# A change to a kernel

A Trainium2 kernel in raw Bass. Each change is traced through the code before it is run; then its result is given, and at the end why.

## The inputs

From the reference program:

~~~python
D_MODEL = 1024
BATCH = 1
SEQ = 256
DEPTH = 2
HEAD_DIM = 64
ROPE_THETA = 10000.0
EPS = 1e-6
SWA_WIDTH = D_MODEL // 2
SWA_Q_HEADS = SWA_WIDTH // HEAD_DIM
SWA_KV_HEADS = SWA_Q_HEADS // 4
SWA_GROUP = SWA_Q_HEADS // SWA_KV_HEADS
WINDOW = 128
BLOCK = 128
DIFF_V_DIM = 2 * HEAD_DIM
DIFF_WIDTH = D_MODEL - SWA_WIDTH
DIFF_HEADS = DIFF_WIDTH // DIFF_V_DIM
MIX_WIDTH = SWA_WIDTH + DIFF_WIDTH
COL_QA = SWA_Q_HEADS * HEAD_DIM
COL_KA = SWA_KV_HEADS * HEAD_DIM
COL_VA = SWA_KV_HEADS * HEAD_DIM
COL_QD = DIFF_HEADS * 2 * HEAD_DIM
COL_KD = DIFF_HEADS * 2 * HEAD_DIM
COL_VD = DIFF_HEADS * DIFF_V_DIM
IN_COLS = COL_QA + COL_KA + COL_VA + COL_QD + COL_KD + COL_VD
SPLITS = [COL_QA, COL_QA + COL_KA, COL_QA + COL_KA + COL_VA,
          COL_QA + COL_KA + COL_VA + COL_QD,
          COL_QA + COL_KA + COL_VA + COL_QD + COL_KD]
D_FF = 3584
N_EXPERTS = 8
TOP_K = 2
MOE_ROWS = 256
N_DENSE = (DEPTH + 1) // 2
N_MOE = DEPTH // 2
N_MOD = 6
def setup_inputs(seed: int = 0) -> dict:
    key = jax.random.key(seed)
    ks = jax.random.split(key, 24)
    f32 = jnp.float32
    nrm = lambda k, shape, s: jax.random.normal(k, shape, f32) * s
    D, F, E = D_MODEL, D_FF, N_EXPERTS
    return {
        "x": nrm(ks[0], (BATCH, SEQ, D), 1.0),
        "c": nrm(ks[1], (BATCH, D), 1.0),
        "positions": jnp.broadcast_to(jnp.arange(SEQ, dtype=jnp.int32)[None, :], (BATCH, SEQ)),
        "ada_w": nrm(ks[2], (DEPTH, D, N_MOD * D), D ** -0.5),
        "ada_b": nrm(ks[3], (DEPTH, N_MOD * D), 0.02),
        "norm_mix_g": 1.0 + nrm(ks[4], (DEPTH, D), 0.02),
        "norm_ffn_g": 1.0 + nrm(ks[5], (DEPTH, D), 0.02),
        "w_in": nrm(ks[6], (DEPTH, D, IN_COLS), D ** -0.5),
        "w_out": nrm(ks[7], (DEPTH, MIX_WIDTH, D), MIX_WIDTH ** -0.5),
        "sink": nrm(ks[8], (DEPTH, SWA_Q_HEADS), 0.5),
        "lam_q1": nrm(ks[9], (DEPTH, HEAD_DIM), 0.1),
        "lam_k1": nrm(ks[10], (DEPTH, HEAD_DIM), 0.1),
        "lam_q2": nrm(ks[11], (DEPTH, HEAD_DIM), 0.1),
        "lam_k2": nrm(ks[12], (DEPTH, HEAD_DIM), 0.1),
        "subln_g": 1.0 + nrm(ks[13], (DEPTH, DIFF_V_DIM), 0.02),
        "ffn_w_gate": nrm(ks[14], (N_DENSE, D, F), D ** -0.5),
        "ffn_w_up": nrm(ks[15], (N_DENSE, D, F), D ** -0.5),
        "ffn_w_down": nrm(ks[16], (N_DENSE, F, D), F ** -0.5),
        "router_w": nrm(ks[17], (N_MOE, D, E), D ** -0.5),
        "moe_w_gate": nrm(ks[18], (N_MOE, E, D, F), D ** -0.5),
        "moe_w_up": nrm(ks[19], (N_MOE, E, D, F), D ** -0.5),
        "moe_w_down": nrm(ks[20], (N_MOE, E, F, D), F ** -0.5),
        "final_g": 1.0 + nrm(ks[21], (D,), 0.02),
    }
def setup_inputs(seed=0):
    import zlib
    import numpy as np
    out = dict(_drawn_inputs(seed))
    spreads = {}
    factors = {'norm_mix_g': 2.72,
     'sink': 64.0,
     'lam_q1': 4.274,
     'lam_q2': 2.974,
     'subln_g': 3.343,
     'final_g': 7.581}
    for name, (base, spread) in spreads.items():
        noise = np.random.default_rng([zlib.crc32(name.encode()), seed]).standard_normal(out[name].shape)
        drawn = base * np.exp(spread * noise) if base else spread * noise
        out[name] = __import__('jax').numpy.asarray(drawn.astype(out[name].dtype))
    for name, factor in factors.items():
        out[name] = (out[name] * factor).astype(out[name].dtype)
    return out
~~~

## The kernel

This version passes the check below. Parts that the changes do not touch are left out, as marked.

~~~python
import collections
import math
from contextlib import ExitStack
import numpy as np
import concourse.bass as bass
from concourse import mybir
ALU = mybir.AluOpType
ACT = mybir.ActivationFunctionType
AX_X = mybir.AxisListType.X
F32 = mybir.dt.float32
F32R = mybir.dt.float32r
I32 = mybir.dt.int32
U32 = mybir.dt.uint32
P = 128
D = 1024
SEQ = 256
DEPTH = 2
NT = SEQ // P
KD = D // P
HEAD = 64
# ... lines 21 to 30 left out
N_EXP = 8
# ... lines 32 to 55 left out
IN_ORDER = [(0, 0), (1, 0), (0, 1), (1, 1)] + [(c, t) for c in range(2, IN_CHUNKS) for t in range(NT)]
IN_BANK = [0, 1, 2, 3, 4, 5, 6, 7, 0, 1]
OUT_ORDER = [(0, 0), (1, 0), (0, 1), (1, 1)]
OUT_BANK = {(0, 0): 2, (1, 0): 4, (0, 1): 3, (1, 1): 5}
# ... lines 60 to 65 left out
NPH = 4
WIDE = (1024, 1024, 1024, 512)
HU = 256
GU_CHUNKS = (4, 4, 4, 2)
DOWN_CHUNKS = (2, 2, 2, 1)
RAWS = 9
# ... lines 72 to 79 stand in the diff
SLOT_BASE = [sum(SLOT_CAP[:s]) for s in range(N_EXP)]
# ... lines 81 to 104 stand in the diff
    for g, chunk in enumerate(chunk_order()):
        if g == ROWS_FROM:
            queue.remove(ROWS_BUF)
# ... lines 108 to 110 left out
        plan[chunk] = (g, b, loads[b], before[b])
        before[b] = g
    return plan, before[ROWS_BUF]
CHUNK_PLAN, ROWS_FREE = plan_chunks()
N_CHUNKS = len(CHUNK_PLAN)
OVER_ORDER = ([("gu", 0, i) for i in range(4)] + [("gu", 1, i) for i in range(4)] + [("down", 0, i) for i in range(2)]
              + [("gu", 2, i) for i in range(4)] + [("down", 1, i) for i in range(2)]
              + [("gu", 3, i) for i in range(2)] + [("down", 2, i) for i in range(2)] + [("down", 3, 0)])
OVER_CHUNKS = len(OVER_ORDER)
OVER_RING = 8
STORED = [16 * sum(STORES[c] for passes in SLOT_PASSES[:s] for c in passes) for s in range(N_EXP)]
LAST_BANK = (0, 2, 3, 4)
# ... lines 123 to 125 left out
def pair(i):
    return (i + 4) % 8
Signals = collections.namedtuple(
# ... lines 129 to 135 stand in the diff
        return 32 * CHUNK_PLAN[(chunk[0], self.s, *chunk[1:])][2]
    def used(self, *chunk):
# ... lines 138 to 144 stand in the diff
        p = OVER_ORDER.index(chunk)
        per = len(range(p % OVER_RING, OVER_CHUNKS, OVER_RING))
        return self.s * (32 * per) + 32 * (p // OVER_RING + 1)
    def used(self, *chunk):
        return self.s * OVER_CHUNKS + (OVER_ORDER.index(chunk) + 1)
# ... lines 150 to 169 left out
        for slot in SPARE:
            holder[slot] = ("parts", IN_BASE[layer] + IN_PARTS)
        one, two = (last + 1) % RING, (last + 2) % RING
        for slot, (of, n) in zip((one, two) + SPARE + (one, two, last, one), ADA_LATER[layer]):
# ... lines 174 to 184 left out
    for (of, n), slot in zip(ADA_DENSE, ADA_DENSE_SLOT):
# ... lines 186 to 189 left out
def build(nc, x_in, c_in, positions, inv_freq, ada_w, ada_b, mix_g, ffn_g, w_in, w_out, sink,
# ... lines 191 to 193 left out
    with ExitStack() as ctx:
# ... lines 195 to 199 left out
        def place(name, shape, dtype, at=None):
            words = int(np.prod(shape[1:]))
            size = words * 4
            return nc.alloc_sbuf_tensor_at(name, shape, dtype, offset=region(size) if at is None else at)
# ... lines 204 to 207 left out
        at = region(2 * CH * 4)
# ... lines 209 to 211 left out
        spare = {slot: raw[r] for slot, r in zip(SPARE, (3, 5))}
        yg = place("y_rows", [P, 2, NT, D], F32, at_raw + ROWS_BUF * CH * 4)
        qk = place("qk", [P, NT, QK_TILES * P], F32, at)
        qkT = place("qkT", [P, QK_TILES, SEQ], F32, at + NT * QK_TILES * P * 4)
        x = place("x", [P, NT, D], F32)
        xn = place("xn", [P, NT, D], F32)
# ... lines 218 to 225 stand in the diff
        m_sgX = place("m_sgX", [P, HU], F32, at + 2048)
        m_actX = place("m_actX", [P, HU], F32, at + 3072)
        maTX = place("m_actTX", [P, 2, P], F32, at + 4096)
        ysbX = place("ysbX", [P, HU], F32, at + 5120)
# ... lines 230 to 232 left out
        at = at_work = region(17 * 1024)
# ... lines 234 to 249 left out
        aTl = place("actT_lo", [P, 2, 2, P], F32R, at + 6144)
        m_sg = place("m_sg", [P, 4, HU], F32, at)
        m_act = place("m_act", [P, 4, HU], F32, at + 4 * HU * 4)
# ... lines 253 to 261 stand in the diff
        before = place("before", [P, P], F32)
        at_mask = region(NT * SEQ * 4)
        mask = place("mask", [P, NT, SEQ], F32, at_mask)
# ... lines 265 to 282 left out
        A = place("A", [P, DEPTH, 2, KD], F32)
# ... lines 284 to 310 left out
        dest_f = place("dest_f", [P, NT, 2], F32)
# ... lines 312 to 318 left out
        pickT = place("pickT", [P, NT, P], F32, at_mask)
# ... lines 320 to 325 left out
        count = over_gate("count", [P, N_EXP])
        key = over_gate("key", [P, N_EXP])
        above = over_gate("above", [P, N_EXP, N_EXP])
        order = over_gate("order", [P, N_EXP])
# ... lines 330 to 347 left out
        rel = over_gate("rel", [P, NT, 2])
# ... lines 349 to 355 left out
        ps = ctx.enter_context(nc.psum_tensor("ps", [P, 8, 512], F32))
# ... lines 357 to 361 left out
        bias_loaded, table_ready = sem("bias_loaded"), sem("table_ready")
# ... lines 363 to 386 left out
        y_last, y_got, y_early, half_sq = sem("y_last"), sem("y_got"), sem("y_early"), sem("half_sq")
# ... lines 388 to 390 left out
        main = signals("m_", m_loaded)
        over = signals("o_", [sem(f"o_loaded{i}") for i in range(OVER_RING)])
        pick_last, turned_pick, pick_copied, last_ps = (
            sem("pick_last"), sem("turned_pick"), sem("pick_copied"), sem("last_ps"))
# ... lines 395 to 427 left out
        def gu_view(t, n):
            return t[:].rearrange("p (k g n) -> p k g n", g=2, n=WIDE[n])
# ... lines 430 to 439 stand in the diff
        def turn_bank(i, one_bank):
            return ps[:, 6, (i % 2) * 2 * P:(i % 2) * 2 * P + 2 * P] if one_bank else ps[:, 6 + i % 2, 0:2 * P]
# ... lines 442 to 448 left out
        def copied(n, i):
# ... lines 450 to 480 left out
        def _(sp):
# ... lines 482 to 492 left out
            def load(name, dst, src):
                slot, holder, _ = plan[name]
                free(holder)
                sp.dma_start(dst, src).then_inc(w_loaded[slot], 16)
            def ada(chunks):
                for layer, n in chunks:
                    slot = plan[("ada", layer, n)][0]
# ... lines 500 to 513 left out
            def columns_in(layer):
                for c in range(IN_CHUNKS) if layer else range(2, IN_CHUNKS):
                    n = 512 if c < IN_CHUNKS - 1 else 256
                    slot = plan[("in", layer, c)][0]
                    load(("in", layer, c), W[:, slot, 0:KD * n].rearrange("p (k n) -> p k n", k=KD),
                         in_v[layer, :, :, 512 * c:512 * c + n])
            def columns_out(layer, c):
                slot = plan[("out", layer, c)][0]
# ... lines 522 to 573 left out
            def overflow():
                with sp.Fori(0, MAX_OVER) as o:
                    used = sp.value_load(table[0:1, 1, bass.ds(o, 1)], min_val=0, max_val=1)
                    with sp.If(used > 0):
                        e = sp.value_load(table[0:1, 0, bass.ds(o + N_EXP, 1)], min_val=0, max_val=N_EXP - 1)
                        z = OverSlot(o)
                        for p, (kind, n, i) in enumerate(OVER_ORDER):
                            if p < OVER_RING:
                                sp.wait_ge(main.used, ROWS_FROM)
                            else:
                                sp.wait_ge(over.used, z.used(*OVER_ORDER[p - OVER_RING]))
                            load_chunk(z, over, e, kind, n, i)
                        sp.wait_ge(over.used, z.used(*OVER_ORDER[-1]))
                        sp.wait_ge(over.stored, o * 80 + 64)
                        sp.dma_start(over_mark[0:1, :], inv_freq[0:1, 0:1]).then_inc(over.stored, 16)
# ... lines 589 to 690 left out
        def _(act):
# ... lines 692 to 697 left out
            def high(q, wslot, hslot, off, n, loaded, freed):
# ... lines 699 to 701 left out
                act.activation(halves(hslot)[0][:, off:off + n], W[:, wslot, off:off + n],
                               ACT.Copy).then_inc(hi_done, 1)
# ... lines 704 to 706 left out
            def square(n, i):
                done, first, step = ((x_loaded, 16 * NT, 0), (x_mixed, 2, 2), (x_ffn, 2, 2), (x_mixed, 6, 2))[n]
                t = tiles_of(n)[i]
                act.wait_ge(done, first + i * step)
                act.activation(xn[:, t, :], x[:, t, :], ACT.Square, accum_out=ssq[:, t:t + 1]).then_inc(sq_done, 1)
# ... lines 712 to 717 left out
            def turned_high(n, i):
# ... lines 719 to 721 left out
                else:
                    act.wait_ge(tr_copied, copied(n, i))
                    src = tmp_part(i)
                act.activation(token_part(hTh, i), src, ACT.Copy).then_inc(tr_hi, 1)
            def lead_turned_high(p):
                i = LEAD_UNITS[p]
                act.wait_ge(tr_copied, p + 1)
                act.activation(token_part(hTh, i), tmp_part(p), ACT.Copy).then_inc(tr_hi, 1)
            def lead_high(c, h):
                q, wslot, hslot, off, n, freed = list(straight_parts("in", 0, c))[h]
                act.wait_ge(half_loaded if h else w_loaded[2], 16 * c + 16)
                act.activation(halves(hslot)[0][:, off:off + n], W[:, wslot, off:off + n],
                               ACT.Copy).then_inc(hi_done, 1)
# ... lines 735 to 737 left out
            def attention(layer):
                for m in range(0, QK_TILES // 2, 2):
                    act.wait_ge(qkT_ps, 7 * layer + m + 1)
                    act.activation(qkT[:, 2 * m:2 * m + 2, :], ps[:, 2, :].rearrange("p (m n) -> p m n", m=2),
                                   ACT.Copy).then_inc(qkT_even, 1)
                for j in range(PAIRS + 2):
# ... lines 744 to 750 left out
                    if j >= 2:
                        for i in range(2 * j - 4, 2 * j - 2):
# ... lines 753 to 757 left out
                            act.activation(PT[:, par, 0:n, :], ps[:, 3, 0:n * P].rearrange("p (k n) -> p k n", k=n),
                                           ACT.Copy).then_inc(pt_done, 1)
# ... lines 760 to 775 left out
            def dense():
                base, nu = FF_BASE[0], 4
                part = lambda b, i: high_part(base, plan["dense"], b, i)
                def silu(b, i):
                    if i < nu - 1:
                        act.wait_ge(gu_ps, b * (nu - 1) + (i + 1))
                    else:
                        act.wait_ge(parts_used, b * PARTS + (base + 4))
                    act.activation(sg[:, i % 2, :], ps[:, 4 + i % 2, 0:HB], ACT.Silu).then_inc(silu_done, 1)
                def turned(b, i, one_bank):
                    act.wait_ge(at_ps, b * nu + (i + 1))
                    act.activation(aTh[:, i % 2, :, :], turn_bank(i, one_bank).rearrange("p (k n) -> p k n", k=2),
                                   ACT.Copy).then_inc(at_hi, 1)
# ... lines 789 to 826 left out
                n = SLOT_CAP[LAST]
                act.dma_start(y_rows[SLOT_BASE[LAST]:, :].rearrange("(s p) n -> p s n", p=n),
                              fing[0:n, :].unsqueeze(1).broadcast_to(
                                  [n, 1 + MAX_OVER * OVER_CAP // n, D])).then_inc(rows_filled, 16)
# ... lines 831 to 833 left out
                last()
            def silu(sig, z, n):
# ... lines 836 to 898 stand in the diff
                        store_rows(over, z, lambda r, n, cols: y_over[bass.ds(o, 1), r:r + n, cols].rearrange(
# ... lines 900 to 911 stand in the diff
            act.activation(cosF[:, :, 0, :], arg[:, 1], ACT.Sin).then_inc(sin_done, 1)
            act.activation(cosF[:, :, 1, :], arg[:, 1], ACT.Sin).then_inc(sin_done, 1)
# ... lines 914 to 944 left out
            act.activation(rwhl[:, :, 0, :], rw[:], ACT.Copy).then_inc(rw_hi, 1)
# ... lines 946 to 981 left out
        def _(dve):
            step = Count(dve_step)
            def then(instruction):
                dve.wait_ge(dve_step, step.mark(instruction))
# ... lines 986 to 1033 left out
            def columns():
                dve.wait_ge(vec_ps, 1)
                then(dve.tensor_copy(vcols[:], ps[:, 3, 0:VECS]))
                dve.tensor_copy(c_rep[:], vcols[:, 0:KD].unsqueeze(2).broadcast_to([P, KD, 32])).then_inc(vec_cols, 1)
            def mod_round(layer, r):
                dve.wait_ge(ada_used, ADA_CHUNKS * layer + 4 * r + 4)
                dve.wait_ge(bias_loaded, 192 if layer else 64)
                bank = 7 if (layer, r) == (1, 0) else 2
                dve.tensor_tensor(modrow[:, r, :], ps[:, bank, :], modrow[:, r, :], ALU.add).then_inc(mod_ready, 1)
            def lead_round(n):
                rows, block, cols = lead_block(n)
                s, a = LEAD[n]
                dve.wait_ge(ada_used, n + 1)
                dve.tensor_copy(block, rows).then_inc(mod_ready if n == 3 else lead_mod, 1)
# ... lines 1048 to 1124 left out
            def rope(layer, c, t):
# ... lines 1126 to 1135 left out
                bank = ps[:, IN_BANK[j], :]
# ... lines 1137 to 1162 left out
            def maxima(layer, j):
                u, par, q, m, t = PAIRS * layer + j, j % 2, j % 4, pair(2 * j), j // 4
                dve.wait_ge(s_ps, u + 1)
                rows = score_rows(par)
# ... lines 1167 to 1253 left out
            def dense():
                base, nu = FF_BASE[0], 4
                part = lambda b, i: low_part(base, b, i)
                def gated(b, i):
                    dve.wait_ge(silu_done, b * nu + (i + 1))
                    dve.tensor_tensor(act_sb[:, i % 2, :], sg[:, i % 2, :], ps[:, 4 + i % 2, HB:2 * HB],
                                      ALU.mult).then_inc(act_done, 1)
                def turned(b, i, one_bank):
# ... lines 1262 to 1314 left out
            def picks(pick_rel, n, between):
                for t in range(NT):
                    i = dve.tensor_scalar(pick[:, t, 0:n], iota_row[:, 0:n], pick_rel[:, t, 0:1], None, ALU.is_equal)
                between(i)
                for t in range(NT):
                    i = dve.scalar_tensor_tensor(out=pick[:, t, 0:n], in0=iota_row[:, 0:n],
# ... lines 1321 to 1367 stand in the diff
                        picks(over_rel, OVER_CAP, half_picked).then_inc(over.pick, 1)
                        dve.wait_ge(over.pick, o + 1)
                        dve.tensor_scalar(over_rel[:], over_rel[:], -float(OVER_CAP), None, ALU.add).then_inc(over_less, 1)
                        dve.wait_ge(over_less, o + 1)
                        for n in range(NPH):
                            gated(over, z, n)
                        dve.wait_ge(main.stored, STORED[LAST])
                        output_rows(over, z).then_inc(over.y, 1)
                        dve.wait_ge(over.stored, o * 80 + 80)
                        dve.memset(over_end[:], 0.0)
            def gates_of_rows():
                dve.wait_ge(gate_ff, 8 * 16 * DEPTH)
                for h in range(2):
                    rows = slice(HEAD * h, HEAD * h + HEAD)
                    dve.tensor_copy(gate2[rows, :], gate[rows, 1, 512 * h:512 * h + 512])
                for q in range(4):
                    rows = slice(32 * q, 32 * q + 32)
                    i = dve.tensor_copy(gateX[rows, :], gate[rows, 1, HU * q:HU * q + HU])
                then(i)
# ... lines 1387 to 1411 stand in the diff
                    for r in range(2):
                        then(dve.scalar_tensor_tensor(out=x[:, t, :], in0=yg[:, r, t, :], scalar=w_before[:, t, r:r + 1],
                                                      in1=x[:, t, :], op0=ALU.mult, op1=ALU.add))
            def last_slot():
                for i in range(2 * NT):
# ... lines 1417 to 1419 left out
                    dve.tensor_tensor(x[:, t, cols], x[:, t, cols], ps[:, LAST_BANK[i], :], ALU.add).then_inc(moe_done, 1)
# ... lines 1421 to 1454 left out
            def places():
# ... lines 1456 to 1465 left out
                i.then_inc(main.pick, 1)
            def shares():
                dve.wait_ge(gap_exp, 1)
                then(dve.tensor_scalar(den2[:], edl[:], 1.0, None, ALU.add))
                then(dve.reciprocal(w12[:, 0, :], den2[:]))
                then(dve.tensor_tensor(w12[:, 1, :], w12[:, 0, :], edl[:], ALU.mult))
            def rows_of_tokens():
# ... lines 1473 to 1511 left out
                dve.tensor_copy(dest[:], dest_f[:].rearrange("p t r -> p (t r)")).then_inc(dest_ready, 1)
            def expert_table():
# ... lines 1514 to 1527 left out
                dve.tensor_copy(table[:], tabf[:]).then_inc(table_ready, 1)
            def split_weights():
                then(dve.tensor_scalar(row_last[:], dest_f[:], -float(SLOT_BASE[LAST]), None, ALU.add))
                then(dve.tensor_scalar(in_last[:], row_last[:], -0.5, None, ALU.is_gt))
                then(dve.scalar_tensor_tensor(out=in_last[:], in0=row_last[:], scalar=SLOT_CAP[LAST] - 0.5,
                                              in1=in_last[:], op0=ALU.is_lt, op1=ALU.mult))
                then(dve.tensor_tensor(w_last[:], in_last[:], w12[:].rearrange("p r t -> p t r"), ALU.mult))
                then(dve.tensor_tensor(w_before[:], w12[:].rearrange("p r t -> p t r"), w_last[:], ALU.subtract))
                for r, to in enumerate((pickw, pickw2)):
                    for t in range(NT):
                        for h in range(2):
                            i = dve.tensor_scalar(to[:, t, HEAD * h:HEAD * h + HEAD], iota_row[:, 0:HEAD],
                                                  row_last[:, t, r:r + 1], w_last[:, t, r:r + 1],
                                                  ALU.is_equal, ALU.mult)
                then(i)
                dve.tensor_tensor(pickw[:], pickw[:], pickw2[:], ALU.add).then_inc(pick_last, 1)
# ... lines 1544 to 1657 left out
        def _(pe):
# ... lines 1659 to 1730 left out
            def project(kind, layer, c, t, ks=range(KD)):
# ... lines 1732 to 1735 left out
                bank = OUT_BANK[(c, t)] if kind == "out" else IN_BANK[IN_ORDER.index((c, t))]
# ... lines 1737 to 1752 left out
            def attention(layer):
# ... lines 1754 to 1765 left out
                def scores_of(j):
# ... lines 1767 to 1769 left out
                    for e in range(2):
                        m = pair(2 * j + e)
                        for h in range(2):
# ... lines 1773 to 1776 left out
                            rows = slice(HEAD * h, HEAD * h + HEAD)
# ... lines 1778 to 1790 left out
                def values(i):
# ... lines 1792 to 1795 left out
                    for h in range(2 if m < 4 else 1):
                        width = HEAD if m < 4 else P
                        col = (m // 2) * HEAD if m < 4 else P + (m - 4) * P
# ... lines 1799 to 1849 left out
            def down(i, ns, b, is_first, is_last=False):
# ... lines 1851 to 1937 left out
            def positions_of():
                pe.wait_ge(chosen_ready, 2)
                at = [slice(i * N_EXP, i * N_EXP + N_EXP) for i in range(3)]
                pe.matmul(ps[:, 5, at[0]], before[:], chosen[:, 0, :], start=True, stop=True)
                for i, first in ((1, ones), (2, ones)):
                    pe.matmul(ps[:, 5, at[i]], first[:], chosen[:, 0, :], start=True, stop=False)
# ... lines 1944 to 1955 stand in the diff
                per = CH // (2 * WIDE[n])
                parts = [(c, b) for b in range(2 if n < NPH - 1 else 1) for c in z.passes if c != "X"]
                parts += [("X", 0)] if "X" in z.passes else []
                for i in range(GU_CHUNKS[n]):
                    buffer = z.buffer("gu", n, i)
                    pe.wait_ge(sig.loaded[buffer], z.loaded("gu", n, i))
# ... lines 1962 to 1970 stand in the diff
                        w = WIDE[n] // 4 if c == "X" else HU
                        for kk in range(per):
                            k = per * i + kk
                            for q in range(4):
                                g, at32 = q // parts32, r + 32 * (q % parts32)
# ... lines 1976 to 1991 stand in the diff
                            m_act[:, 2 * (c == "B") + q // 2, (q % 2) * P:(q % 2) * P + P])
# ... lines 1993 to 2007 stand in the diff
                                stationary = maT[:, c == "B", 2 * i + j % 2, HEAD * (j // 2):HEAD * (j // 2) + HEAD]
                            elif n < NPH - 1:
                                stationary = maTX[:, q % 2, 32 * (q // 2):32 * (q // 2) + 32]
                            else:
# ... lines 2012 to 2054 stand in the diff
                        for n in range(1, NPH):
                            unit_sums(over, z, n)
                            down_sums(over, z, n - 1)
                            turn_units(over, z, n)
# ... lines 2059 to 2076 stand in the diff
            pe.transpose(ps[:, 3, 0:VECS], vecrows[:], ident[0:VECS, 0:VECS]).then_inc(vec_ps, 1)
            pe.wait_ge(vec_cols, 1)
            lead_chunk(0)
# ... lines 2080 to 2157 left out
~~~

## The check

Each version is built for the chip and then run in the instruction-level simulator with its race detector on. The run must end, and the outputs must be finite and agree with the reference within bounds. A version can fail by a data race, a semaphore race, a deadlock, NaN or inf, wrong values, a read of memory that it has not written, or a refusal by the build. The simulator fills memory that was never written with NaN and refuses most reads of bytes that still belong to an earlier tile. The race detector takes semaphore waits and drains, with what follows from them, as order. Queue order serves between TensorE's matmuls and transposes, except in the row-tile case below; on another engine it does not order a compute instruction's write after an earlier compute instruction's read, whatever the distance. It also counts as data races, when nothing orders them, two engines on one PSUM bank and 32-partition quadrant, reads included; two matmuls from different row tiles of one tiling mode into one bank and quadrant; and two Pool instructions in which different Q7 cores both read or both write the same 16 partitions, the cores being counted from each operand's start partition. A wait on an engine's compute instruction covers its earlier compute instructions. Most reads of SBUF or PSUM bytes last written under another tensor's name are refused, padding included.

## Change 1, to the kernel above

~~~diff
--- before.py
+++ after.py
@@ -72,8 +72,9 @@
 FIRST_USE = (0, 1, 3, 5, 2, 4, 6, 7, 8)
 ROWS_BUF = 8
 ROWS_FROM = 147
-SLOT_RANK = (0, 4, 5, 1, 6, 3, 2, 7)
-SLOT_PASSES = ("AX", "A", "A", "ABX", "A", "AX", "AB", "A")
+SLOT_RANK = (0, 1, 6, 3, 7, 2, 4, 5)
+SLOT_PASSES = ("A", "ABX", "X", "AX", "X", "AB", "A", "A")
+GROUPS = ((0,), (1, 2), (3, 4), (5, 6), (7,))
 OVER_PASSES = "AB"
 PASS_ROWS = {"A": 64, "B": 64, "X": 32}
 SLOT_CAP = [sum(PASS_ROWS[c] for c in passes) for passes in SLOT_PASSES]
@@ -81,24 +82,37 @@
 OVER_BASE = sum(SLOT_CAP)
 OVER_CAP = 128
 LAST = N_EXP - 1
-MOST = max(SLOT_CAP)
+GROUP_OF = [j for j, group in enumerate(GROUPS) for s in group]
+GROUP_CAP = [sum(SLOT_CAP[s] for s in group) for group in GROUPS]
+GROUP_BASE = [SLOT_BASE[group[0]] for group in GROUPS]
+MOST = max(GROUP_CAP)
+GROUP_AT = [0, max(GROUP_CAP[0::2])]
+ROWS_WIDE = GROUP_AT[1] + max(GROUP_CAP[1::2])
 UNIT_BANKS = {"A": (0, 1), "B": (2, 3), "X": (4,)}
-DOWN_BANK = {"A": 5, "B": 6, "X": 7}
 TURN_AT = {"A": 1, "B": 3, "X": 4}
 STORES = {"A": 2, "B": 2, "X": 4}
+DOWN_AT = ({"A": (5, 0)}, {"A": (5, 0), "B": (6, 0), "X": (7, 0)}, {"X": (7, HU)}, {"A": (5, 0), "X": (7, 0)},
+           {"X": (7, HU)}, {"A": (5, 0), "B": (6, 0)}, {"A": (7, 0)}, {"A": (5, 0)})
+SHARES_BANK = (2, 4)
+DOWN_FREE = (0, 1, 0, 2, 3, 4, 5, 6)
+OVER_DOWN_AT = {"A": (5, 0), "B": (6, 0)}
+GATHER_BANKS = ((2, 3, 6, 7), (0, 1, 2, 3), (0, 1, 2, 3), (4,))
+FIRST_GATHER = (2,)
+OVER_GATHER = (2, 3)
+STEPS = [(s, n) for group in GROUPS for n in range(NPH) for s in group]
 def pass_row(passes, c):
     return sum(PASS_ROWS[d] for d in passes[:passes.index(c)])
+def step_before(s, n):
+    p = STEPS.index((s, n))
+    return [STEPS[p - 1]] if p and (s, n) != (LAST, 0) else []
+def ended_by(s, n):
+    return step_before(s, n) + ([(s, n)] if n == NPH - 1 and s >= LAST - 1 else [])
 def chunk_order():
     order = []
-    for s in range(N_EXP):
-        for n in range(NPH):
-            order += [("gu", s, n, i) for i in range(GU_CHUNKS[n])]
-            if n:
-                order += [("down", s, n - 1, i) for i in range(DOWN_CHUNKS[n - 1])]
-            elif s not in (0, LAST):
-                order += [("down", s - 1, NPH - 1, 0)]
-        if s >= LAST - 1:
-            order += [("down", s, NPH - 1, 0)]
+    for s, n in STEPS:
+        order += [("gu", s, n, i) for i in range(GU_CHUNKS[n])]
+        for t, m in ended_by(s, n):
+            order += [("down", t, m, i) for i in range(DOWN_CHUNKS[m])]
     return order
 def plan_chunks():
     queue, loads, before, plan = list(FIRST_USE), [0] * RAWS, [None] * RAWS, {}
@@ -129,7 +143,11 @@
     "Signals", "loaded used silu act turned copied pick gathered rows y stored")
 class MainSlot:
     def __init__(self, s):
-        self.s, self.passes, self.rows_at = s, SLOT_PASSES[s], s % 2
+        j = GROUP_OF[s]
+        self.s, self.passes, self.rows_at = s, SLOT_PASSES[s], GROUP_AT[j % 2] + SLOT_BASE[s] - GROUP_BASE[j]
+        self.down_at, self.down_free, self.starts = DOWN_AT[s], DOWN_FREE[s], s not in SHARES_BANK
+    def at(self, n):
+        return STEPS.index((self.s, n)) + 1
     def buffer(self, *chunk):
         return CHUNK_PLAN[(chunk[0], self.s, *chunk[1:])][1]
     def loaded(self, *chunk):
@@ -138,7 +156,10 @@
         return CHUNK_PLAN[(chunk[0], self.s, *chunk[1:])][0] + 1
 class OverSlot:
     def __init__(self, s):
-        self.s, self.passes, self.rows_at = s, OVER_PASSES, 0
+        self.s, self.passes, self.rows_at = s, OVER_PASSES, GROUP_AT[1]
+        self.down_at, self.down_free, self.starts = OVER_DOWN_AT, 0, True
+    def at(self, n):
+        return self.s * NPH + (n + 1)
     def buffer(self, *chunk):
         return OVER_ORDER.index(chunk) % OVER_RING
     def loaded(self, *chunk):
@@ -218,8 +239,8 @@
         at = region(2 * KD * SEQ * 4)
         hTh = place("hT_hi", [P, KD, SEQ], F32R, at)
         hTl = place("hT_lo", [P, KD, SEQ], F32R, at + KD * SEQ * 4)
-        hX = place("hX", [P, 2, KD, MOST], F32, at)
-        ysb = place("ysb", [P, 3, 512], F32, at + 2 * KD * MOST * 4)
+        hX = place("hX", [P, KD, ROWS_WIDE], F32, at)
+        ysb = place("ysb", [P, 3, 512], F32, at + KD * ROWS_WIDE * 4)
         at = region(3 * 512 * 4)
         modrow = place("modrow", [P, 3, 512], F32, at)
         gate2 = place("gate2", [P, 512], F32, at)
@@ -253,9 +274,9 @@
         maT = place("m_actT", [P, 2, 4, P], F32, at + 8 * HU * 4)
         at_pick = at + 12 * HU * 4
         pick = place("pick", [P, NT, MOST], F32, at_pick)
-        pickw = place("pickw", [P, NT, P], F32, at_pick + 1280)
-        pickw2 = place("pickw2", [P, NT, P], F32, at_pick + 2304)
-        gateX = place("gateX", [P, HU], F32, at_pick + 3328)
+        pickw = place("pickw", [P, NT, P], F32, at_pick + NT * MOST * 4)
+        pickw2 = place("pickw2", [P, NT, P], F32, at_pick + NT * MOST * 4 + 1024)
+        gateX = place("gateX", [P, HU], F32, at_pick + NT * MOST * 4 + 2048)
         ident = place("ident", [P, P], F32)
         iota_row = place("iota_row", [P, MOST], F32)
         ones = place("ones", [P, P], F32)
@@ -430,10 +451,7 @@
         pair_banks = ps.rearrange("p (a b) n -> p a b n", b=2)
         def wide_passes(passes):
             return sum(c != "X" for c in passes)
-        def gather_banks(before):
-            return (2, 3, 6) if "B" not in before else (3,) if "X" in before else (4,)
-        def gathered_at(passes, banks, k):
-            n = sum(PASS_ROWS[c] for c in passes)
+        def gathered_at(n, banks, k):
             per = 512 // n
             return ps[:, banks[k // per], (k % per) * n:(k % per) * n + n]
         hg_ff = [t[:].rearrange("p c (k g n) -> p c k g n", k=4, g=2) for t in (Hg, Lg)]
@@ -836,63 +854,61 @@
                 a, b = wide_passes(z.passes), 2 if n < NPH - 1 else 1
                 act.wait_ge(sig.used, z.used("gu", n, GU_CHUNKS[n] - 1))
                 if "X" in z.passes:
-                    act.activation(m_sgX[:, 0:WIDE[n] // 4], ps[:, 4, 0:WIDE[n] // 4], ACT.Silu)
-                act.activation(m_sg.rearrange("p (a b) n -> p a b n", b=2)[:, 0:a, 0:b, :],
-                               pair_banks[:, 0:a, 0:b, 0:HU], ACT.Silu).then_inc(sig.silu, 1)
+                    i = act.activation(m_sgX[:, 0:WIDE[n] // 4], ps[:, 4, 0:WIDE[n] // 4], ACT.Silu)
+                if a:
+                    i = act.activation(m_sg.rearrange("p (a b) n -> p a b n", b=2)[:, 0:a, 0:b, :],
+                                       pair_banks[:, 0:a, 0:b, 0:HU], ACT.Silu)
+                i.then_inc(sig.silu, 1)
             def turned_units(sig, z, n):
                 j = 4 if n < NPH - 1 else 2
-                act.wait_ge(sig.turned, z.s * NPH + (n + 1))
+                act.wait_ge(sig.turned, z.at(n))
                 if "X" in z.passes:
-                    act.activation(maTX[:, 0:j // 2, :], ps[:, 4, 0:j * HEAD].rearrange("p (j n) -> p j n", n=P),
-                                   ACT.Copy)
+                    i = act.activation(maTX[:, 0:j // 2, :], ps[:, 4, 0:j * HEAD].rearrange("p (j n) -> p j n", n=P),
+                                       ACT.Copy)
                 for c in z.passes:
                     if c != "X":
                         i = act.activation(maT[:, c == "B", 0:j, :],
                                            ps[:, TURN_AT[c], 0:j * P].rearrange("p (j n) -> p j n", n=P), ACT.Copy)
                 i.then_inc(sig.copied, 1)
-            def modulated_rows(sig, z, banks):
-                n = sum(PASS_ROWS[c] for c in z.passes)
-                act.wait_ge(sig.gathered, z.s + 1)
+            def modulated_rows(sig, count, at, n, banks):
+                act.wait_ge(sig.gathered, count)
                 for k in range(KD):
-                    a = act.activation(hX[:, z.rows_at, k, 0:n], gathered_at(z.passes, banks, k), ACT.Identity,
+                    a = act.activation(hX[:, k, at:at + n], gathered_at(n, banks, k), ACT.Identity,
                                        bias=modc[:, 1, 3, k:k + 1], scale=A[:, 1, 1, k:k + 1])
                 a.then_inc(sig.rows, 1)
+            def modulated_group(j, banks):
+                modulated_rows(main, j + 1, GROUP_AT[j % 2], GROUP_CAP[j], banks)
             def store_rows(sig, z, to):
                 act.wait_ge(sig.y, z.s + 1)
                 for c in z.passes:
                     r = pass_row(z.passes, c)
                     for h in range(STORES[c]):
                         n, w = PASS_ROWS[c], D // STORES[c]
-                        src = ysbX[n * h:n * h + n, :] if c == "X" else ysb[n * h:n * h + n, DOWN_BANK[c] - 5, :]
+                        src = ysbX[n * h:n * h + n, :] if c == "X" else ysb[n * h:n * h + n, z.down_at[c][0] - 5, :]
                         act.dma_start(to(r, n, slice(w * h, w * h + w)), src).then_inc(sig.stored, 16)
             def store_main(s):
                 store_rows(main, MainSlot(s),
                            lambda r, n, cols: y_rows[SLOT_BASE[s] + r:SLOT_BASE[s] + r + n, cols])
-            def slot(s):
+            def step(s, n):
                 z = MainSlot(s)
-                silu(main, z, 0)
-                turned_units(main, z, 0)
-                if s not in (0, LAST):
-                    store_main(s - 1)
-                for n in (1, 2):
-                    silu(main, z, n)
-                    turned_units(main, z, n)
-                if s < LAST:
-                    modulated_rows(main, MainSlot(s + 1), gather_banks(z.passes))
-                else:
-                    act.wait_ge(turned_pick, 1)
-                    act.activation(pickT[:], ps[:, 2, 0:NT * P].rearrange("p (t n) -> p t n", t=NT),
-                                   ACT.Copy).then_inc(pick_copied, 1)
-                silu(main, z, 3)
-                turned_units(main, z, 3)
-                if s == LAST - 1:
-                    store_main(s)
+                if n == NPH - 1 and s == GROUPS[GROUP_OF[s]][-1]:
+                    if s < LAST:
+                        modulated_group(GROUP_OF[s] + 1, GATHER_BANKS[GROUP_OF[s]])
+                    else:
+                        act.wait_ge(turned_pick, 1)
+                        act.activation(pickT[:], ps[:, 2, 0:NT * P].rearrange("p (t n) -> p t n", t=NT),
+                                       ACT.Copy).then_inc(pick_copied, 1)
+                silu(main, z, n)
+                turned_units(main, z, n)
+                for t, m in ended_by(s, n):
+                    if m == NPH - 1 and t < LAST:
+                        store_main(t)
             def overflow():
                 with act.Fori(0, MAX_OVER) as o:
                     used = act.value_load(table[0:1, 1, bass.ds(o, 1)], min_val=0, max_val=1)
                     with act.If(used > 0):
                         z = OverSlot(o)
-                        modulated_rows(over, z, (2, 3))
+                        modulated_rows(over, o + 1, z.rows_at, OVER_CAP, OVER_GATHER)
                         for n in range(NPH):
                             silu(over, z, n)
                             turned_units(over, z, n)
@@ -900,12 +916,12 @@
                             "a p n -> p (a n)"))
             def experts():
                 act.wait_ge(gate_ff, 8 * 16 * DEPTH)
-                modulated_rows(main, MainSlot(0), (2, 3))
-                for s in range(LAST):
-                    slot(s)
-                act.wait_ge(table_ready, 1)
-                overflow()
-                slot(LAST)
+                modulated_group(0, FIRST_GATHER)
+                for s, n in STEPS:
+                    if (s, n) == (LAST, 0):
+                        act.wait_ge(table_ready, 1)
+                        overflow()
+                    step(s, n)
             square(0, 0)
             square(0, 1)
             act.wait_ge(arg_ready, 1)
@@ -1321,47 +1337,54 @@
                                                  scalar=pick_rel[:, t, 1:2], in1=pick[:, t, 0:n],
                                                  op0=ALU.is_equal, op1=ALU.add)
                 return i
-            def picks_of(s):
-                then(dve.tensor_scalar(rel[:], dest_f[:], -float(SLOT_BASE[s]), None, ALU.add))
-                dve.wait_ge(main.gathered, s)
-                picks(rel, SLOT_CAP[s], then).then_inc(main.pick, 1)
+            def picks_of(j):
+                then(dve.tensor_scalar(rel[:], dest_f[:], -float(GROUP_BASE[j]), None, ALU.add))
+                dve.wait_ge(main.gathered, j)
+                picks(rel, GROUP_CAP[j], then).then_inc(main.pick, 1)
             def gated(sig, z, n):
                 a, b = wide_passes(z.passes), 2 if n < NPH - 1 else 1
-                dve.wait_ge(sig.silu, z.s * NPH + (n + 1))
+                dve.wait_ge(sig.silu, z.at(n))
                 if "X" in z.passes:
                     w = WIDE[n] // 4
-                    dve.tensor_tensor(m_actX[:, 0:w], m_sgX[:, 0:w], ps[:, 4, w:2 * w], ALU.mult)
-                at = [m.rearrange("p (a b) n -> p a b n", b=2)[:, 0:a, 0:b, :] for m in (m_act, m_sg)]
-                dve.tensor_tensor(at[0], at[1], pair_banks[:, 0:a, 0:b, HU:2 * HU], ALU.mult).then_inc(sig.act, 1)
+                    i = dve.tensor_tensor(m_actX[:, 0:w], m_sgX[:, 0:w], ps[:, 4, w:2 * w], ALU.mult)
+                if a:
+                    at = [m.rearrange("p (a b) n -> p a b n", b=2)[:, 0:a, 0:b, :] for m in (m_act, m_sg)]
+                    i = dve.tensor_tensor(at[0], at[1], pair_banks[:, 0:a, 0:b, HU:2 * HU], ALU.mult)
+                i.then_inc(sig.act, 1)
             def output_rows(sig, z):
                 a = wide_passes(z.passes)
                 dve.wait_ge(sig.used, z.used("down", NPH - 1, 0))
                 if "X" in z.passes:
-                    dve.tensor_tensor(ysbX[:], ps[:, 7, 0:HU], gateX[:], ALU.mult)
-                return dve.tensor_tensor(ysb[:, 0:a, :], ps[:, 5:5 + a, :],
-                                         gate2[:].unsqueeze(1).broadcast_to([P, a, 512]), ALU.mult)
+                    bank, col = z.down_at["X"]
+                    i = dve.tensor_tensor(ysbX[:], ps[:, bank, col:col + HU], gateX[:], ALU.mult)
+                if a:
+                    bank = z.down_at["A"][0]
+                    i = dve.tensor_tensor(ysb[:, bank - 5:bank - 5 + a, :], ps[:, bank:bank + a, :],
+                                          gate2[:].unsqueeze(1).broadcast_to([P, a, 512]), ALU.mult)
+                return i
             def output_main(s):
                 if s:
                     dve.wait_ge(main.stored, STORED[s])
                 output_rows(main, MainSlot(s)).then_inc(main.y, 1)
-            def slot(s):
-                z = MainSlot(s)
-                gated(main, z, 0)
-                if s not in (0, LAST):
-                    output_main(s - 1)
-                if s < LAST:
-                    picks_of(s + 1)
-                gated(main, z, 1)
-                gated(main, z, 2)
-                gated(main, z, 3)
-                if s == LAST - 1:
-                    output_main(s)
+            def step_of(s, n):
+                gated(main, MainSlot(s), n)
+                for t, m in ended_by(s, n):
+                    if m == NPH - 1 and t < LAST:
+                        output_main(t)
+                j = GROUP_OF[s]
+                if (s, n) == (GROUPS[j][0], 0) and j < len(GROUPS) - 1:
+                    picks_of(j + 1)
+                if (s, n) == (0, 0):
+                    gates_of_rows()
+                if (s, n) == (0, 1):
+                    shares()
+                    split_weights()
             def overflow():
                 with dve.Fori(0, MAX_OVER) as o:
                     used = dve.value_load(table[0:1, 1, bass.ds(o, 1)], min_val=0, max_val=1)
                     with dve.If(used > 0):
                         z = OverSlot(o)
-                        dve.wait_ge(main.gathered, N_EXP)
+                        dve.wait_ge(main.gathered, len(GROUPS))
                         def half_picked(i):
                             i.then_inc(over_picked, 1)
                             dve.wait_ge(over_picked, o + 1)
@@ -1387,25 +1410,14 @@
             def experts():
                 rows_of_tokens()
                 expert_table()
-                gated_first()
-                for s in range(1, LAST):
-                    slot(s)
-                dve.wait_ge(table_ready, 1)
-                overflow()
-                slot(LAST)
+                for s, n in STEPS:
+                    if (s, n) == (LAST, 0):
+                        dve.wait_ge(table_ready, 1)
+                        overflow()
+                    step_of(s, n)
                 earlier_slots()
                 dve.wait_ge(main.used, MainSlot(LAST).used("down", NPH - 1, 0))
-                dve.tensor_tensor(ysb[:, 2, :], ps[:, 5, :], gate2[:], ALU.mult).then_inc(y_last, 1)
-            def gated_first():
-                z = MainSlot(0)
-                gated(main, z, 0)
-                picks_of(1)
-                gates_of_rows()
-                gated(main, z, 1)
-                shares()
-                split_weights()
-                gated(main, z, 2)
-                gated(main, z, 3)
+                dve.tensor_tensor(ysb[:, 0, :], ps[:, 5, :], gate2[:], ALU.mult).then_inc(y_last, 1)
             def earlier_slots():
                 dve.wait_ge(y_got, 16 * 2 * NT)
                 for t in range(NT):
@@ -1944,12 +1956,11 @@
                     mm = pe.matmul(ps[:, 5, at[i]], (before if i == 1 else ones)[:], chosen[:, 1, :],
                                    start=False, stop=True)
                 mm.then_inc(pos_ps, 1)
-            def gather(sig, z, banks):
-                n = sum(PASS_ROWS[c] for c in z.passes)
-                pe.wait_ge(sig.pick, z.s + 1)
+            def gather(sig, count, n, banks):
+                pe.wait_ge(sig.pick, count)
                 for k in range(KD):
                     for t in range(NT):
-                        mm = pe.matmul(gathered_at(z.passes, banks, k), xn[:, t, k * P:k * P + P], pick[:, t, 0:n],
+                        mm = pe.matmul(gathered_at(n, banks, k), xn[:, t, k * P:k * P + P], pick[:, t, 0:n],
                                        start=(t == 0), stop=(t == NT - 1))
                 mm.then_inc(sig.gathered, 1)
             def unit_sums(sig, z, n, between=None):
@@ -1962,9 +1973,9 @@
                     weights = gu_view(raw[buffer], n)
                     waited = i > 0 or (n == 0 and (sig is over or z.s == 0))
                     for c, b in parts:
-                        bank, r = UNIT_BANKS[c][b], pass_row(z.passes, c)
+                        bank, r = UNIT_BANKS[c][b], z.rows_at + pass_row(z.passes, c)
                         if not waited and bank in TURN_AT.values():
-                            pe.wait_ge(sig.copied, z.s * NPH + n)
+                            pe.wait_ge(sig.copied, z.at(n) - 1)
                             waited = True
                         rows = PASS_ROWS[c]
                         groups, parts32 = P // rows, rows // 32
@@ -1976,16 +1987,14 @@
                                 at = w * (groups * b + g)
                                 mm = pe.matmul(
                                     ps[32 * q:32 * q + 32, bank, 0:2 * w].rearrange("p (g n) -> p g n", g=2),
-                                    hX[:, z.rows_at, k, at32:at32 + 32], weights[:, kk, :, at:at + w],
+                                    hX[:, k, at32:at32 + 32], weights[:, kk, :, at:at + w],
                                     start=(k == 0), stop=(k == KD - 1), skip_group_check=True)
                     mm.then_inc(sig.used, 1)
                     if i == 0 and between is not None:
                         between()
             def turn_units(sig, z, n):
-                pe.wait_ge(sig.act, z.s * NPH + (n + 1))
+                pe.wait_ge(sig.act, z.at(n))
                 j = 4 if n < NPH - 1 else 2
-                if n == NPH - 1 and sig is main and z.s < LAST and TURN_AT["B"] in gather_banks(z.passes):
-                    pe.wait_ge(sig.rows, z.s + 2)
                 for c in z.passes:
                     for q in range(j // 2 if c == "X" else j):
                         src = m_actX[:, q * P:q * P + P] if c == "X" else (
@@ -1993,15 +2002,16 @@
                         mm = pe.transpose(ps[:, TURN_AT[c], q * P:q * P + P], src, ident[:])
                 mm.then_inc(sig.turned, 1)
             def down_sums(sig, z, n):
-                pe.wait_ge(sig.copied, z.s * NPH + (n + 1))
-                if n == 0 and sig is main and z.s:
-                    pe.wait_ge(sig.y, z.s)
+                pe.wait_ge(sig.copied, z.at(n))
+                if n == 0 and z.down_free:
+                    pe.wait_ge(main.y, z.down_free)
                 for i in range(DOWN_CHUNKS[n]):
                     buffer = z.buffer("down", n, i)
                     pe.wait_ge(sig.loaded[buffer], z.loaded("down", n, i))
                     for c in z.passes:
                         rows = PASS_ROWS[c]
                         w = rows * D // P
+                        bank, col = z.down_at[c]
                         for j in range(4):
                             q = 4 * i + j
                             if c != "X":
@@ -2012,43 +2022,38 @@
                                 stationary = maTX[:, 0, 32 * q:32 * q + 32]
                             for quarter in range(4):
                                 g, half = quarter // (rows // 32), quarter % (rows // 32)
-                                mm = pe.matmul(ps[32 * quarter:32 * quarter + 32, DOWN_BANK[c], 0:w],
+                                mm = pe.matmul(ps[32 * quarter:32 * quarter + 32, bank, col:col + w],
                                                stationary[:, 32 * half:32 * half + 32],
                                                raw[buffer][:, D * j + w * g:D * j + w * g + w],
-                                               start=(n == 0 and q == 0), stop=(n == NPH - 1 and j == 3),
+                                               start=(n == 0 and q == 0 and z.starts), stop=(n == NPH - 1 and j == 3),
                                                skip_group_check=True)
                     mm.then_inc(sig.used, 1)
-            def slot(s):
-                z = MainSlot(s)
+            def step(s, n):
+                z, j = MainSlot(s), GROUP_OF[s]
                 def next_rows():
-                    banks = gather_banks(z.passes)
-                    if TURN_AT["B"] in banks and "B" in z.passes:
-                        pe.wait_ge(main.copied, z.s * NPH + 3)
-                    gather(main, MainSlot(s + 1), banks)
+                    gather(main, j + 2, GROUP_CAP[j + 1], GATHER_BANKS[j])
                 def last_picks():
                     pe.wait_ge(pick_last, 1)
                     for t in range(NT):
                         mm = pe.transpose(ps[:, 2, t * P:t * P + P], pickw[:, t, :], ident[:])
                     mm.then_inc(turned_pick, 1)
-                pe.wait_ge(main.rows, s + 1)
-                unit_sums(main, z, 0)
-                if s not in (0, LAST):
-                    down_sums(main, MainSlot(s - 1), NPH - 1)
-                turn_units(main, z, 0)
-                for n in range(1, NPH):
-                    unit_sums(main, z, n, (next_rows if s < LAST else last_picks) if n == NPH - 1 else None)
-                    down_sums(main, z, n - 1)
-                    turn_units(main, z, n)
-                if s >= LAST - 1:
-                    down_sums(main, z, NPH - 1)
+                if (s, n) == (GROUPS[j][0], 0):
+                    pe.wait_ge(main.rows, j + 1)
+                ends = n == NPH - 1 and s == GROUPS[j][-1]
+                unit_sums(main, z, n, (next_rows if s < LAST else last_picks) if ends else None)
+                for t, m in step_before(s, n):
+                    down_sums(main, MainSlot(t), m)
+                turn_units(main, z, n)
+                if n == NPH - 1 and s >= LAST - 1:
+                    down_sums(main, z, n)
             def overflow():
                 with pe.Fori(0, MAX_OVER) as o:
                     used = pe.value_load(table[0:1, 1, bass.ds(o, 1)], min_val=0, max_val=1)
                     with pe.If(used > 0):
                         z = OverSlot(o)
                         pe.wait_ge(main.y, LAST)
-                        pe.wait_ge(main.rows, N_EXP)
-                        gather(over, z, (2, 3))
+                        pe.wait_ge(main.rows, len(GROUPS))
+                        gather(over, o + 1, OVER_CAP, OVER_GATHER)
                         pe.wait_ge(over.rows, o + 1)
                         unit_sums(over, z, 0)
                         turn_units(over, z, 0)
@@ -2059,18 +2064,18 @@
                         down_sums(over, z, NPH - 1)
                         pe.wait_ge(over.y, o + 1)
             def experts():
-                gather(main, MainSlot(0), (2, 3))
-                for s in range(LAST):
-                    slot(s)
-                pe.wait_ge(table_ready, 1)
-                overflow()
-                slot(LAST)
+                gather(main, 1, GROUP_CAP[0], FIRST_GATHER)
+                for s, n in STEPS:
+                    if (s, n) == (LAST, 0):
+                        pe.wait_ge(table_ready, 1)
+                        overflow()
+                    step(s, n)
                 pe.wait_ge(pick_copied, 1)
                 pe.wait_ge(y_last, 1)
                 for i in range(4):
                     t, h = tiles_of(2 * DEPTH)[i // 2], i % 2
                     rows = slice(HEAD * h, HEAD * h + HEAD)
-                    pe.matmul(ps[:, LAST_BANK[i], :], pickT[rows, t, :], ysb[rows, 2, :],
+                    pe.matmul(ps[:, LAST_BANK[i], :], pickT[rows, t, :], ysb[rows, 0, :],
                               start=True, stop=True).then_inc(last_ps, 1)
             pe.wait_ge(setup_done, SETUP)
             pe.wait_ge(vec_silu, 1)
~~~

### Trace

1. Hunks in order.
 - Constants: passes become A, ABX, X, AX, X, AB, A, A. GROUPS, `DOWN_AT`, `DOWN_FREE`, gather banks and STEPS are new, and `chunk_order` walks STEPS.
 - MainSlot/OverSlot: `rows_at`, `down_at`, `down_free`, `starts`, `at(n)`.
 - SBUF: hX becomes [P, KD, ROWS_WIDE]; pick, pickw, pickw2, gateX and iota_row follow MOST.
 - ACT: silu, turned_units, modulated rows, stores and steps.
 - DVE: picks per group, gated, output_rows, step_of, and ysb index 0 for the last slot.
 - PE: gather, unit_sums, turn_units, down_sums with (bank, col), and step.

2. Sizes. SLOT_CAP is 64, 160, 32, 96, 32, 128, 64, 64. GROUP_CAP is 64, 192, 128, 192, 64, so MOST is 192, GROUP_AT is [0, 128] and ROWS_WIDE is 320. hX takes 8*320*4 = 10240 bytes, equal to the old 2*8*160*4. In the work region pick starts at 12288, and gateX ends at 12288+1536+2048+1024 = 16896, within 17408. iota_row grows by 128 bytes. The total cannot be formed from the printed lines, and the growth is small.

3. Chunk order against PE order. PE's `step` runs unit_sums(s,n), down_sums of `step_before`, turn_units, then its own down when n is 3 and s is 6 or 7. `chunk_order` appends gu, then `ended_by`, which is the same list. Each slot has 14+7 = 21 chunks, and (7,0) pulls in no earlier down, so 147 chunks come before it and ROWS_FROM holds. The `used` thresholds agree.

4. Are the gather banks free? Group 1 uses n=192, two blocks per bank, banks 2, 3, 6, 7, issued inside (0,3), which uses banks 0, 1 and 5. Group 2 uses n=128, banks 0 and 1, inside (2,3). That unit_sums first meets bank 4 and waits `copied >= at(2,3)-1`, so the turned bank 1 of (1,3) has been read. Bank 0 was covered by the act wait in turn_units(1,3). Group 3 uses banks 0 to 3 inside (4,3), likewise. Group 4 uses bank 4 inside (6,3); (5,0) already waited for copied of (4,3). The next group's first unit_sums waits `main.rows, j + 1`, which covers ACT's reads. Removing the old rows wait in turn_units is harmless, because the closing slots turn in bank 1 or 4, never in a bank being gathered.

5. hX halves. Groups alternate columns 0.. and 128..; group j+1 is written only after `gathered`, which follows PE's matmuls of group j-1. TensorE matmuls complete in order. Overflow writes 128:256 while group 4's 0:64 stays live. This closes on `rows_at = GROUP_AT[1]`.

6. Interleaved scratch. silu(2,0) writes m_sgX after used gu(2,0), which PE issues after turn_units(1,0), which waited act(1,0). m_actX and maTX follow the same chain: down_sums(1,0) precedes turn_units(2,0) on PE, and ACT's maTX write waits on that turn.

7. Accumulation in shared bank 7. Slot 1 X owns columns 0:256 with start; slot 2 X owns 256:512 with `starts` False. down(1,0) runs at step (2,0) and down(2,0) at (1,1), so slot 1's start clears every quadrant first and slot 2 overwrites on clear bits. The PSUM page of the Trainium skill gives this idiom: the first flag only on the first matmul issued in that bank and quadrant, with disjoint columns. Values are right.

8. Who reads bank 7 while the partner is still accumulating? DVE's output_main(1) belongs to ended_by(2,3), so it runs after gated(2,3). It waits for used of down(1,3), then reads `ps[:, bank, col:col + HU]` with bank 7, columns 0:256, all four quadrants. PE's sequence is:
 - (2,3): unit_sums(2,3), down_sums(1,3), turn_units(2,3);
 - (3,0): unit_sums(3,0), then down_sums(2,3), which writes bank 7, columns 256:512, all quadrants.
 Does any wait put output_main(1) ahead of down_sums(2,3)?

9. The waits on the way. `pe.wait_ge(main.rows, 3)` comes from ACT's modulated_group(2), itself behind gathered 3 and pick 3; that pick was made on DVE at (1,0), long before. unit_sums(3,0) waits copied at(2,3). That follows turn_units(2,3), which follows gated(2,3), which precedes output_main(1) on DVE. ACT's y wait for slot 1 is in store_main(1), after copied was incremented. Weight loads are tied to `used` where the SP code is printed; the main loading loop is left out. In down_sums itself the y wait reads `if n == 0 and z.down_free`; here n is 3, and DOWN_FREE[2] is 0 anyway. The remaining wait is copied at(2,3). So y = 2 is never required before this write.

10. Are disjoint columns a defence? The PSUM page says a collision goes by bank and 32-partition quadrant, not by address, and was measured for disjoint columns. The check counts a PE write and a DVE read there as a race. The distance through unit_sums(3,0) is time, not order.

11. A second pair. down(3,0) runs at step (4,0), writes bank 7 columns 0:256 and waits `main.y >= DOWN_FREE[3] = 2`. output_main(2) runs at DVE step (3,0) after gated(3,0), reads bank 7 columns 256:512 and produces y = 3. unit_sums(4,0) waits only copied of (3,0), again ahead of that output. This is unordered too. The pattern recurs with output_main(3) at (4,3) against down_sums(4,3) at (5,0).

12. Remaining down banks. Slot 1 waits y >= 1 for bank 5; slot 4 waits 3, covering slot 2's columns; slot 5 waits 4 for bank 5; slot 6 waits 5 for bank 7; slot 7 waits 6 for bank 5. These hold.

13. Stores. Outputs finish in slot order 0 to 6, so STORED[s] counts match. At (6,3) DVE does output_main(5), then waits for its stores, which ACT issues once y reaches 6; no cycle appears. Slot 6 writes ysb index 2 and the last slot index 0, whose slot-5 readers were covered by STORED[6]. Overflow iterations end on `over.stored, o * 80 + 80`.

14. Legality. X-only slots skip the empty wide instruction through `if a`, and `i` is set by the X branch in silu, gated, output_rows and turned_units. Whether 32-row slots suffice depends on routing and on left-out lines; overflow exists for excess rows.

15. Weighing. Counts, banks for gathers, SBUF overlays and accumulation bits agree. The fault met first is bank 7: DVE's read in output_main(1) and PE's down_sums(2,3) share all quadrants with no semaphore between them, and the pattern recurs for slots 2 and 3. The dependency graph lacks this edge on every schedule, so a data race is the forecast. Residual doubt lies in the unseen SP waits and in whether the detector needs overlap in time.

Verdict before the run: it fails with a data race (chance of passing: 13 in 100).

### Result

The version failed with a data race.

~~~text
PsumBankConflict: PSUM bank conflict (core 0): PE WRITE(ps) and the earlier DVE READ(ps) both use PSUM bank 7, partitions 0-31, and nothing orders them: the earlier instruction is DVE instruction #680 and engine PE is only synchronized with DVE instructions through #679.
Prior Instruction I-4069 : DVE TensorTensor wait:S[m_used]>=62 out=[dt.float32@ysbX_77_set:[[256, 128], [1, 256]]] in=[dt.float32@ps_set+3584:[[4096, 128], [1, 256]], dt.float32@gateX_103_set:[[256, 128], [1, 256]]] op=AluOpType.mult 
Current Instruction I-8413 :  PE Matmult wait:S[m_loaded5]>=256 out=[dt.float32@ps_set+3840:[[4096, 32], [1, 256]]] in=[dt.float32@raw5_59_set:[[4096, 128], [1, 256]], dt.float32@m_actTX_76_set:[[256, 128], [1, 32]]] start_tensor_calc=False stop_tensor_calc=False tile_size=(128, 32) tile_position=(0, 0) 
~~~

## Trying a fix

Steps 8 and 9 found it: DVE #680 is output_main(1) reading bank 7; PE, synchronized only through #679, is down_sums(2,3) writing it. The repair must wait for y 2 there, and likewise y 4 before down_sums(4,3) and y 3 before down_sums(3,0), as step 11 lists.

~~~diff
--- before.py
+++ after.py
@@ -95,5 +95,5 @@
            {"X": (7, HU)}, {"A": (5, 0), "B": (6, 0)}, {"A": (7, 0)}, {"A": (5, 0)})
 SHARES_BANK = (2, 4)
-DOWN_FREE = (0, 1, 0, 2, 3, 4, 5, 6)
+DOWN_FREE = (0, 1, 0, 3, 3, 4, 5, 6)
 OVER_DOWN_AT = {"A": (5, 0), "B": (6, 0)}
 GATHER_BANKS = ((2, 3, 6, 7), (0, 1, 2, 3), (0, 1, 2, 3), (4,))
@@ -2006,4 +2006,6 @@
                 if n == 0 and z.down_free:
                     pe.wait_ge(main.y, z.down_free)
+                if n == NPH - 1 and not z.starts:
+                    pe.wait_ge(main.y, z.s)
                 for i in range(DOWN_CHUNKS[n]):
                     buffer = z.buffer("down", n, i)
~~~

Each bank 7 write that follows a partner's output now waits for it. The outputs need only downs, gated units and stores that precede the new waits, so no cycle appears. Each later y increment follows a down after the wait, so the counts are ordered. What remains is a hidden fault: row capacity for the new slot sizes, or a left-out line that assumes the old slots. The printed parts agree, so a pass is likely. Chance of passing: 80 in 100.

The patched version passed the check.

The run confirms that the three orders together clear the check; none was tested alone, and the patched version was not run on a chip. It is a cure: PE now waits for the outputs that read bank 7. What it gives up is the overlap of `down_sums(2,3)` with `output_main(1)` and of the two like pairs. Interleaving and shared banks stay. Slot 4's wait for y >= 3 adds nothing on PE, since slot 3 has already waited for it.

## Why change 1 failed

Rule: the check counts two engines on one PSUM bank and 32-partition quadrant, with nothing ordering them, as a race, whatever the columns. Before the change one slot's down sums ran at a time, begun behind `pe.wait_ge(sig.y, z.s)`.

A chip is exposed too: the PSUM page of the Trainium skill has PE writes and VectorE reads colliding at disjoint columns, with an error and mostly wrong reads. Whether these would overlap in time is not run.

The trace in hindsight. Steps 8 to 10 decided it. The recounts hold: hX 10240 bytes, gateX ending at 16896, ROWS_WIDE 320, 147 chunks before the last slot. The second pairs in step 11 follow from the code, but no run showed them as faults; the patched version orders both. The result settles the doubt about unseen SP waits for this pair, and the message words the conflict by order, `nothing orders them`, naming no overlap in time. Step 2's SBUF total and step 14's routing rested on left-out lines; the patched version, which leaves sizes and passes alone, passed with them.

To carry over. When slots are interleaved so that two share a PSUM bank at disjoint columns, check each evacuation of one half against every later matmul into the other half, the last partial sums included, not only against the first write that starts an accumulation.
